# Encoder mixer: earlier weight splits in the wide projection, and pooling front ends and modulation dots moved into the second attention

A Trainium2 kernel in Tile, reviewed for correctness before it was run.

## The reference

~~~python
import jax, jax.numpy as jnp
from jax import lax
import numpy as np
D_MODEL = 1024
BATCH = 1
SEQ = 512
DEPTH = 2
CHUNK = 64
LEFT_CHUNKS = 8
BAND = (LEFT_CHUNKS + 1) * CHUNK
HEAD_DIM = 64
N_HEADS_A = 8
N_HEADS_C = 8
WIDTH_A = N_HEADS_A * HEAD_DIM
WIDTH_C = N_HEADS_C * HEAD_DIM
POOL_WINDOWS = (2, 4, 8, 16)
N_POOL_GROUPS = 4
POOL_GROUP_DIM = 128
WIDTH_B = N_POOL_GROUPS * POOL_GROUP_DIM
REL_CLIP = 128
N_REL = 2 * REL_CLIP + 1
N_BRANCHES = 3
D_FF = 2816
Q_BLOCK = 128
N_MOD = 9
EPS = 1e-6
NEG_INF = -1e30
SPLIT_SIZES = (WIDTH_A, WIDTH_A, WIDTH_A, WIDTH_B, WIDTH_C, WIDTH_C, WIDTH_C, N_HEADS_C, N_BRANCHES * D_MODEL)
D_IN = sum(SPLIT_SIZES)
SPLIT_POINTS = tuple(int(p) for p in np.cumsum(SPLIT_SIZES)[:-1])
kernel_name = "hybrid_chunk_causal_encoder"
def rms_norm(x, gain):
    xf = x.astype(jnp.float32)
    y = xf * lax.rsqrt(jnp.mean(xf * xf, axis=-1, keepdims=True) + EPS)
    return (y * gain.astype(jnp.float32)).astype(x.dtype)
def modulate(h, shift, scale):
    return h * (1 + scale[:, None, :]) + shift[:, None, :]
def swiglu(h, w_gate, w_up, w_down):
    return (jax.nn.silu(h @ w_gate) * (h @ w_up)) @ w_down
def chunked_relpos_attention(q, k, v, gq, gk, rel_bias):
    B, S, H, dh = q.shape
    nc = S // CHUNK
    qf = rms_norm(q, gq).astype(jnp.float32) * (dh ** -0.5)
    kf = rms_norm(k, gk).astype(jnp.float32)
    qc = qf.reshape(B, nc, CHUNK, H, dh)
    pad = ((0, 0), (LEFT_CHUNKS * CHUNK, 0), (0, 0), (0, 0))
    kp = jnp.pad(kf, pad).reshape(B, nc + LEFT_CHUNKS, CHUNK, H, dh)
    vp = jnp.pad(v, pad).reshape(B, nc + LEFT_CHUNKS, CHUNK, H, dh)
    band_idx = np.arange(nc)[:, None] + np.arange(LEFT_CHUNKS + 1)[None, :]
    kb = kp[:, band_idx].reshape(B, nc, BAND, H, dh)
    vb = vp[:, band_idx].reshape(B, nc, BAND, H, dh)
    logits = jnp.einsum('bnqhd,bnkhd->bhnqk', qc, kb)
    rel = np.arange(CHUNK)[:, None] + LEFT_CHUNKS * CHUNK - np.arange(BAND)[None, :]
    rel_idx = np.clip(rel, -REL_CLIP, REL_CLIP) + REL_CLIP
    bias = rel_bias[:, rel_idx].astype(jnp.float32)
    valid = np.repeat(band_idx >= LEFT_CHUNKS, CHUNK, axis=1)
    logits = jnp.where(valid[None, None, :, None, :], logits + bias[None, :, None], NEG_INF)
    p = jax.nn.softmax(logits, axis=-1).astype(v.dtype)
    out = jnp.einsum('bhnqk,bnkhd->bnqhd', p, vb)
    return out.reshape(B, S, H * dh)
def multiscale_pool(u, w_pool, pool_scale):
    B, S, _ = u.shape
    uf = u.astype(jnp.float32)
    cs = jnp.concatenate([jnp.zeros((B, 1, WIDTH_B), jnp.float32), jnp.cumsum(uf, axis=1)], axis=1)
    t = jnp.arange(S, dtype=jnp.float32)
    diffs = []
    for g, w in enumerate(POOL_WINDOWS):
        sl = slice(g * POOL_GROUP_DIM, (g + 1) * POOL_GROUP_DIM)
        csg = cs[:, :, sl]
        upper = csg[:, 1:]
        lower = jnp.pad(csg[:, :S + 1 - w], ((0, 0), (w - 1, 0), (0, 0)))
        count = jnp.minimum(t + 1, float(w))[None, :, None]
        diffs.append((upper - lower) / count - uf[:, :, sl])
    d = jnp.stack(diffs, axis=2).astype(u.dtype)
    y = jnp.einsum('bsgc,gce->bsge', d, w_pool).reshape(B, S, WIDTH_B)
    return y * pool_scale
def forgetting_attention(q, k, v, gq, gk, f_logit):
    B, S, H, dh = q.shape
    qf = rms_norm(q, gq).astype(jnp.float32) * (dh ** -0.5)
    kf = rms_norm(k, gk).astype(jnp.float32)
    cum_logf = jnp.cumsum(jax.nn.log_sigmoid(f_logit.astype(jnp.float32)), axis=1)
    cum_k = cum_logf.transpose(0, 2, 1)
    kpos = jnp.arange(S)
    def block(i):
        start = i * Q_BLOCK
        qb = lax.dynamic_slice_in_dim(qf, start, Q_BLOCK, axis=1)
        cq = lax.dynamic_slice_in_dim(cum_k, start, Q_BLOCK, axis=2)
        logits = jnp.einsum('bqhd,bkhd->bhqk', qb, kf) + (cq[..., None] - cum_k[:, :, None, :])
        qpos = start + jnp.arange(Q_BLOCK)
        mask = kpos[None, :] <= qpos[:, None]
        logits = jnp.where(mask[None, None], logits, NEG_INF)
        p = jax.nn.softmax(logits, axis=-1).astype(v.dtype)
        return jnp.einsum('bhqk,bkhd->bqhd', p, v)
    out = lax.map(block, jnp.arange(S // Q_BLOCK))
    return out.transpose(1, 0, 2, 3, 4).reshape(B, S, H * dh)
def hybrid_mixer(h, w_in, qk_gain, rel_bias, forget_bias, w_pool, pool_scale, w_branch, w_out):
    B, S, _ = h.shape
    proj = h @ w_in
    qa, ka, va, ub, qc, kc, vc, f_lin, g_lin = jnp.split(proj, SPLIT_POINTS, axis=-1)
    ha = lambda t: t.reshape(B, S, N_HEADS_A, HEAD_DIM)
    hc = lambda t: t.reshape(B, S, N_HEADS_C, HEAD_DIM)
    ya = chunked_relpos_attention(ha(qa), ha(ka), ha(va), qk_gain[0], qk_gain[1], rel_bias)
    yb = multiscale_pool(ub, w_pool, pool_scale)
    yc = forgetting_attention(hc(qc), hc(kc), hc(vc), qk_gain[2], qk_gain[3], f_lin + forget_bias)
    ys = jnp.stack([ya, yb, yc], axis=2)
    branch = jnp.einsum('bsnw,nwd->bsnd', ys, w_branch)
    gates = jax.nn.sigmoid(g_lin.reshape(B, S, N_BRANCHES, D_MODEL))
    merged = jnp.sum(gates * branch, axis=2)
    return merged @ w_out
def setup_inputs(seed: int = 0) -> dict:
    key = jax.random.key(seed)
    ks = jax.random.split(key, 18)
    nrm = lambda k, shape, s: jax.random.normal(k, shape, jnp.float32) * s
    return {
        "x": nrm(ks[0], (BATCH, SEQ, D_MODEL), 1.0),
        "c": nrm(ks[1], (BATCH, D_MODEL), 1.0),
        "w_ada": nrm(ks[2], (DEPTH, D_MODEL, N_MOD * D_MODEL), 0.5 * D_MODEL ** -0.5),
        "b_ada": nrm(ks[3], (DEPTH, N_MOD * D_MODEL), 0.02),
        "norm_gain": 1.0 + nrm(ks[4], (DEPTH, 3, D_MODEL), 0.05),
        "ffn_w_gate": nrm(ks[5], (DEPTH, 2, D_MODEL, D_FF), D_MODEL ** -0.5),
        "ffn_w_up": nrm(ks[6], (DEPTH, 2, D_MODEL, D_FF), D_MODEL ** -0.5),
        "ffn_w_down": nrm(ks[7], (DEPTH, 2, D_FF, D_MODEL), D_FF ** -0.5),
        "w_in": nrm(ks[8], (DEPTH, D_MODEL, D_IN), D_MODEL ** -0.5),
        "qk_gain": 1.0 + nrm(ks[9], (DEPTH, 4, HEAD_DIM), 0.05),
        "rel_bias": nrm(ks[10], (DEPTH, N_HEADS_A, N_REL), 0.5),
        "forget_bias": 1.0 + 3.0 * jax.random.uniform(ks[11], (DEPTH, N_HEADS_C), jnp.float32),
        "w_pool": nrm(ks[12], (DEPTH, N_POOL_GROUPS, POOL_GROUP_DIM, POOL_GROUP_DIM), POOL_GROUP_DIM ** -0.5),
        "pool_scale": 1.0 + nrm(ks[13], (DEPTH, WIDTH_B), 0.05),
        "w_branch": nrm(ks[14], (DEPTH, N_BRANCHES, WIDTH_A, D_MODEL), WIDTH_A ** -0.5),
        "w_out": nrm(ks[15], (DEPTH, D_MODEL, D_MODEL), D_MODEL ** -0.5),
    }
def reference(x, c, w_ada, b_ada, norm_gain, ffn_w_gate, ffn_w_up, ffn_w_down, w_in, qk_gain,
              rel_bias, forget_bias, w_pool, pool_scale, w_branch, w_out):
    B = x.shape[0]
    c_act = jax.nn.silu(c)
    for l in range(DEPTH):
        mod = (c_act @ w_ada[l] + b_ada[l]).reshape(B, N_MOD, D_MODEL)
        h = modulate(rms_norm(x, norm_gain[l, 0]), mod[:, 0], mod[:, 1])
        x = x + 0.5 * mod[:, 2][:, None, :] * swiglu(h, ffn_w_gate[l, 0], ffn_w_up[l, 0], ffn_w_down[l, 0])
        h = modulate(rms_norm(x, norm_gain[l, 1]), mod[:, 3], mod[:, 4])
        x = x + mod[:, 5][:, None, :] * hybrid_mixer(h, w_in[l], qk_gain[l], rel_bias[l], forget_bias[l],
                                                      w_pool[l], pool_scale[l], w_branch[l], w_out[l])
        h = modulate(rms_norm(x, norm_gain[l, 2]), mod[:, 6], mod[:, 7])
        x = x + 0.5 * mod[:, 8][:, None, :] * swiglu(h, ffn_w_gate[l, 1], ffn_w_up[l, 1], ffn_w_down[l, 1])
    return x
_drawn_inputs = setup_inputs
def setup_inputs(seed=0):
    import zlib
    import numpy as np
    out = dict(_drawn_inputs(seed))
    spreads = {}
    factors = {'norm_gain': 2.765, 'qk_gain': 8.0, 'rel_bias': 4.331, 'pool_scale': 5.154}
    for name, (base, spread) in spreads.items():
        noise = np.random.default_rng([zlib.crc32(name.encode()), seed]).standard_normal(out[name].shape)
        drawn = base * np.exp(spread * noise) if base else spread * noise
        out[name] = __import__('jax').numpy.asarray(drawn.astype(out[name].dtype))
    for name, factor in factors.items():
        out[name] = (out[name] * factor).astype(out[name].dtype)
    return out
~~~

## The kernel before

This version passed the check below.

Parts that the change does not touch are left out, as marked.

~~~python
import contextlib
import numpy as np
import concourse.bass as bass
import concourse.tile as tile
from concourse import mybir
from concourse.masks import make_identity
F32 = mybir.dt.float32
F32R = mybir.dt.float32r
I32 = mybir.dt.int32
AF = mybir.ActivationFunctionType
ALU = mybir.AluOpType
AX = mybir.AxisListType
P = 128
T = 512
D = 1024
KD = D // P
FF = 2816
KF = FF // P
L = 2
H = 8
HD = 64
NT = T // P
EPS = 1e-6
NEG = -1e30
BIG = 3.0e38
WINDOWS = (2, 4, 8, 16)
FVOFF = (0, 128, 384, 768)
FVLEN = 1280
def encoder_kernel(tc, xT, c, w_ada, b_ada, gains, w_gate, w_up, w_down, w_qkv, w_f, w_ubg,
# ... lines 30 to 32 left out
    def open_pool(**kw):
        p = tc.tile_pool(**kw)
# ... lines 35 to 42 left out
    NB, NRAW = 17, 2
# ... lines 44 to 46 left out
    def st(shape, dt, tag, bufs):
        return sb.tile(shape, dt, tag=tag, bufs=bufs, name=nm(tag))
    def acc(shape=(P, T)):
        return ps.tile(list(shape), F32, tag="acc", bufs=4, name=nm("acc"))
    def mmt(shape=(P, T)):
        return ps.tile(list(shape), F32, tag="mm", bufs=4, name=nm("mm"))
    def blk(tag, dt=F32R):
        bufs = {"xv": 4, "v2": 4, "b": NB}[tag]
        return st([P, 2, T], dt, tag, bufs)
# ... lines 56 to 62 left out
    class Task:
        def __init__(self, due, fn, group=None):
            self.due, self.fn, self.group = due, fn, group
        def run(self):
            fn, self.fn = self.fn, None
            if fn is not None:
                fn()
    def later(delay, fn, group=None):
        t = Task(pe[0] + delay, fn, group)
        tasks.append(t)
        return t
    def poll(everything=False, group=None):
        if polling[0]:
            return
# ... lines 77 to 99 left out
    ident = cp.tile([P, P], F32, name="ident")
    make_identity(nc, ident)
    ones = cp.tile([P, P], F32, name="ones")
    nc.vector.memset(ones, 1.0)
    silc = [st([P, D], F32, "b", NB)]
    sil_dram = dr.tile([1, D], F32, name="sil_dram")
# ... lines 106 to 123 left out
    badac = cp.tile([P, L, 9, KD], F32, name="badac")
    nc.sync.dma_start(badac, b_ada)
    gainc = cp.tile([P, L, 3, KD], F32, name="gainc")
    nc.sync.dma_start(gainc, gains)
    qkgc = cp.tile([P, L, 4], F32, name="qkgc")
    psc = cp.tile([P, L, 4], F32, name="psc")
    fbc = cp.tile([H, L], F32, name="fbc")
    icnt = cp.tile([P, 4, 16], F32, name="icnt")
    cmask = cp.tile([P, P], F32, name="cmask")
# ... lines 133 to 135 left out
    qg8 = cp.tile([P, L, 4], F32, name="qg8")
# ... lines 137 to 141 left out
    hhi = cp.tile([P, KD, T], F32R, name="hhi")
    hlo = cp.tile([P, KD, T], F32R, name="hlo")
    x_dram = dr.tile([4, P, 2 * T], F32, name="x_dram")
    fv_dram = [dr.tile([H, FVLEN], F32, name=f"fv_dram{l}") for l in range(L)]
    th_dram = [dr.tile([3, 4, P, 2 * T], F32, name=f"th_dram{l}") for l in range(L)]
    u_dram = [dr.tile([4, P, T], F32, name=f"u_dram{l}") for l in range(L)]
# ... lines 148 to 155 left out
    modc = cp.tile([P, L, 9, KD], F32, name="modc")
    apre = cp.tile([P, L, 3, KD], F32, name="apre")
# ... lines 158 to 187 left out
    MOD_RATE = [1.0]
# ... lines 189 to 198 left out
    def side_work(side=True):
# ... lines 200 to 203 left out
        elif side and in_ffn[0] and mod_tag[0] != "raw":
            mod_credit[0] += MOD_RATE[0]
            while mod_credit[0] >= 1.0:
                mod_credit[0] -= 1.0
                mod_pop()
    def wchunk(src, shape, side=True, spare=None, lo_eng=None, keep=False):
        lo_eng = lo_eng or nc.vector
        side_work(side)
# ... lines 212 to 245 left out
    HALF = T // 2
    class Norm:
# ... lines 248 to 254 left out
        def sq(self, d, hs):
# ... lines 256 to 271 left out
            nc.scalar.activation(self.xa[d // 2][:, d % 2, cols], x, AF.Identity, scale=apre[:, self.l, self.s, d:d + 1])
        def front(self, hs, bank):
            if self.state[hs] > 0:
                return
# ... lines 276 to 283 left out
            for t in range(2):
                nc.vector.tensor_scalar(w[:, HALF + t * P:HALF + (t + 1) * P], ident, r[:, t:t + 1], None, op0=ALU.mult)
        def back(self, hs, bank):
            self.back_start(hs, bank)
            while self.pieces[hs]:
                self.pieces[hs].pop(0)()
        def back_start(self, hs, bank):
            if self.state[hs] > 1:
                return
# ... lines 293 to 309 left out
            for d in range(KD):
                later(STEP * d, lambda d=d: self.pieces[hs].pop(0)() if len(self.pieces[hs]) == KD - d else None)
    def split_to(hi, lo, src):
        nc.scalar.copy(hi, src)
        nc.vector.tensor_tensor(lo, src, hi.bitcast(F32), op=ALU.subtract)
# ... lines 315 to 361 left out
    STEP = 3
    T_FIRST, T_STEP = 40, 16
    FIRST, SECOND = slice(0, HALF), slice(HALF, T)
    def minus(o, a, b):
        nc.vector.tensor_tensor(o, a, b, op=ALU.subtract)
    class Blocks:
        def __init__(self, xa=None, bias=None):
# ... lines 369 to 372 left out
            self.todo = [lambda fn=fn, i=i + m: fn(i) for steps in (one, two) for m in range(2) for fn, i in steps]
        def schedule(self, start, step):
            count = len(self.todo)
            for i in range(count):
# ... lines 377 to 401 left out
        def operand(self, name):
# ... lines 403 to 407 left out
            return [tuple(part[:, k % 2, cols] for part in self.parts[q0 + k // 2]) for k in range(4)]
    def seven(srcs, blocks, bank):
        raws = []
        for src in srcs:
# ... lines 412 to 458 left out
    class Ffn:
# ... lines 460 to 467 left out
        def prefetch_weights(self):
            self.pre = [self.gate_up(0, 0, spare="ptb"), self.gate_up(1, 0, spare="ptb"), self.gate_up(0, 1, spare="b")]
        def unit(self, o, w, cols=slice(0, T), ks=range(KD)):
            for k in ks:
                triple(o[:, cols], w[0][:, k, :], w[1][:, k, :], hhi[:, k, cols], hlo[:, k, cols],
                       k == 0, k == KD - 1)
        def act(self, n, pg, pu, sg=None):
            if sg is None:
                sg = apply([pg], AF.Silu)
# ... lines 477 to 485 left out
        def run(self, nxt):
# ... lines 487 to 490 left out
            for part, (f0, nf) in enumerate(parts):
# ... lines 492 to 539 left out
                for c0 in (0, T):
                    def src(c):
                        r0 = (f0 + 2 * c) * P
                        return w_down[l, s, r0:r0 + 2 * P, c0:c0 + T].rearrange("(k p) c -> p k c", p=P)
                    def ops(hi, lo, kt, j):
                        return (hi[:, j * P:(j + 1) * P], lo[:, j * P:(j + 1) * P],
                                acts[kt][:, 0, :], acts[kt][:, 1, :])
# ... lines 547 to 560 left out
        def start(self):
# ... lines 562 to 588 left out
            def h(d):
# ... lines 590 to 592 left out
                nc.scalar.activation(hhi[:, d, :], t, AF.Identity, scale=a, bias=b)
                tb = mmt()
                nc.scalar.activation(tb, t, AF.Identity, scale=a, bias=b)
                nc.vector.tensor_tensor(hlo[:, d, :], tb, hhi[:, d, :].bitcast(F32), op=ALU.subtract)
                if d + 1 < KD:
                    with tc.issue_after(ready[0]):
                        mod_step(l, 0, d + 1, "v2")
                    with tc.issue_after(scaled):
                        ready[0] = mod_step(l, 1, d + 1, "v2")
            def product(d, w):
                for n in range(3):
                    for which in range(2):
# ... lines 605 to 607 left out
            for d in range(KD):
                w = wchunk(w_first[d], (6, P), side=False, lo_eng=nc.gpsimd)
                h(d)
                product(d, w)
            gate.clear()
            in_start[0] = False
            late_inputs()
            return [self.act(n, *pgs[n]) for n in range(3)]
    def qkv_chunk(l, col, c, **kw):
        return wchunk(w_qkv[l, 2 * c * P:(2 * c + 2) * P, col * T:(col + 1) * T]
                      .rearrange("(k p) c -> p k c", p=P), (2, T), **kw)
    def proj(l, col, evac):
        accs = [acc() for _ in range(NT)]
        def three(t, k, hi, lo):
            tk = slice(t * P, (t + 1) * P)
            triple(accs[t], hhi[:, k, tk], hlo[:, k, tk], hi, lo, k == 0, k == KD - 1)
        for c in range(2):
            hi, lo = qkv_chunk(l, col, c)
            for kk in range(2):
                for t in range(NT):
                    three(t, 2 * c + kk, hi[:, kk, :], lo[:, kk, :])
                    yield
        held = [(c, *qkv_chunk(l, col, c)) for c in (2, 3)]
        for t in range(NT):
            for c, hi, lo in held:
                for kk in range(2):
                    three(t, 2 * c + kk, hi[:, kk, :], lo[:, kk, :])
                    yield
            evac(t, accs[t])
    class Values:
        def __init__(self, tag, res):
            self.tag, self.res, self.sums = tag, res, None
            res.extend([None] * NT)
        def sum_tile(self):
            if self.sums is None:
                self.sums = st([P, NT, T], F32, "ptb", 2)
            return self.sums
        def done(self, t):
# ... lines 646 to 652 left out
    class Keys:
# ... lines 654 to 657 left out
        def sum_tile(self):
            if self.sums is None:
                self.sums = st([P, NT, T], F32, "ptb", 2)
                self.ss = st([P, NT, H], F32, "qss", 2)
            return self.sums
        def done(self, t, a=None):
            a = self.sums[:, t, :] if a is None else a
            sq = t2(T)
            nc.scalar.activation(sq, a, AF.Square)
# ... lines 667 to 670 left out
        def begin(self):
            qn, ss, gcol, is_q = self.sums, self.ss, self.gcol, self.is_q
            norm_of = {}
            def first():
# ... lines 675 to 678 left out
                next(norm_of["steps"])
            def step():
                norm_of["r"] = next(norm_of["steps"])
            def scale(t):
# ... lines 683 to 685 left out
            def turn(p):
                pt = mmt()
                for t in range(NT):
                    nc.tensor.transpose(pt[:, t * P:(t + 1) * P], qn[:, t, p * P:(p + 1) * P], ident)
                pe[0] += 2.2
                b = blk("b")
                if is_q:
                    self.lows.append(blk("b"))
                lows = self.lows
                first, second = slice(0, HD), slice(HD, P)
                for odd, (own, other) in enumerate(((first, second), (second, first))):
# ... lines 697 to 704 left out
                    nc.vector.scalar_tensor_tensor(low, pt[own, :], gc, dst[own, :].bitcast(F32),
                                                   op0=ALU.mult, op1=ALU.subtract)
                self.res.append((b, lows[p]) if is_q else b)
            todo = [first, step, step, step] + [lambda t=t: scale(t) for t in range(NT)]
            todo += [lambda p=p: turn(p) for p in range(4)]
            turns.append(todo)
            for n in range(8):
                later(PACE * n, lambda n=n: todo.pop(0)() if len(todo) == 12 - n else None)
            def ready(p):
                if len(todo) >= 4 - p:
                    if heads[0] < (Q_GATE if is_q else K_GATE)[p]:
                        later(8, lambda: ready(p))
                    else:
                        while len(todo) >= 4 - p:
                            todo.pop(0)()
            for p in range(4):
                later(TURN + 12 * p, lambda p=p: ready(p))
    def proj_qk(l, col, keys):
        yield from proj(l, col, keys.evac)
        keys.begin()
    def split_chunk(raw):
        hi, lo = st([P, 2, T], F32R, "whi", 3), st([P, 2, T], F32R, "wlo", 3)
        with behind("scalar"):
            nc.scalar.copy(hi, raw)
        with behind("vector"):
            nc.vector.tensor_tensor(lo, raw, hi.bitcast(F32), op=ALU.subtract)
        return hi, lo
    def qkv_raw(l, col, kh, c, tag):
        side_work()
        raw = st([P, 2, T], F32, tag, {"b": NB, "raw": NRAW}[tag])
        r0 = (4 * kh + 2 * c) * P
        src = w_qkv[l, r0:r0 + 2 * P, col * T:(col + 1) * T].rearrange("(k p) c -> p k c", p=P)
        last["dma"] = nc.sync.dma_start(raw, src).ins
        return raw
    def wide(l, cols, outs, blocks, order, pre=None):
        first, second = outs
        banks = {}
        kept = {}
        two = (0, 1)
        def bank(name):
            if name not in banks:
                banks[name] = [(mmt if name == "y" else acc)() for _ in two]
            return banks[name]
        def product(name, left, right, start):
            o = bank(name)
            for c in two:
                hi, lo = left(c)
                pairs = [(t, kk) for t in two for kk in two]
                for n, (t, kk) in enumerate(pairs + pairs):
                    bh, bl = blocks.operand(right)[2 * c + kk]
                    tk = slice(t * P, (t + 1) * P)
                    poll()
                    if n < 4:
                        mm(o[t], bh[:, tk], hi[:, kk, :], start=start and c == 0 and kk == 0, stop=False,
                           skip_group_check=True)
                        mm(o[t], bl[:, tk], hi[:, kk, :], start=False, stop=False, skip_group_check=True)
                        pe[0] += 2.0
                    else:
                        mm(o[t], bh[:, tk], lo[:, kk, :], start=False, stop=c == 1 and kk == 1,
                           skip_group_check=True)
                        pe[0] += 1.0
        def copy_out(name, out, t0, done=False):
            for t in two:
                nc.scalar.copy(out.sum_tile()[:, t0 + t, :], banks[name][t])
                if done:
                    out.done(t0 + t)
        def add_out(name, out, t0):
            for t in two:
                s = out.sum_tile()[:, t0 + t, :]
                nc.vector.tensor_tensor(s, banks[name][t], s, op=ALU.add)
                out.done(t0 + t)
        def p1():
            if pre is None:
                kept["a11"] = [qkv_raw(l, cols[0], 0, c, "b") for c in two]
                product("x", lambda c: split_chunk(kept["a11"][c]), "B11", True)
            else:
                kept["a11"] = [p[2] for p in pre[:2]]
                kept["a12"] = [pre[2][:2], split_chunk(qkv_raw(l, cols[0], 1, 1, "raw"))]
                product("x", lambda c: pre[c][:2], "B11", True)
            copy_out("x", first, 0)
        def p2():
            def left(c):
                if pre is not None:
                    return kept["a12"][c]
                raw = qkv_raw(l, cols[0], 1, c, "raw")
                parts = split_chunk(raw)
                if "s2" in kept:
                    minus(kept["s2"][c], raw, kept["s2"][c])
                    kept["s4"] = kept["s2"]
                return parts
            product("y", left, "B21", True)
            add_out("y", first, 0)
        def p5():
            kept["a21"], kept["s1"] = [], []
            def left(c):
                a21 = qkv_raw(l, cols[1], 0, c, "b")
                a22 = qkv_raw(l, cols[1], 1, c, "raw")
                s1 = st([P, 2, T], F32, "b", NB)
                nc.vector.tensor_tensor(s1, a21, a22, op=ALU.add)
                kept["a21"].append(a21)
                kept["s1"].append(s1)
                return split_chunk(s1)
            product("w", left, "T1", True)
            copy_out("w", second, 2)
        def p6():
            kept["s2"] = kept["s1"]
            def left(c):
                minus(kept["s2"][c], kept["s1"][c], kept["a11"][c])
                return split_chunk(kept["s2"][c])
            product("x", left, "T2", False)
            copy_out("x", first, 2)
        def p7():
            def left(c):
                minus(kept["a11"][c], kept["a11"][c], kept["a21"][c])
                return split_chunk(kept["a11"][c])
            product("x", left, "T3", False)
            add_out("x", second, 2)
        def p3():
            def left(c):
                if "s4" in kept:
                    return split_chunk(kept["s4"][c])
                raw = qkv_raw(l, cols[0], 1, c, "raw")
                minus(kept["s2"][c], raw, kept["s2"][c])
                return split_chunk(kept["s2"][c])
            product("w", left, "B22", False)
            add_out("w", first, 2)
        def p4():
            product("x", lambda c: split_chunk(qkv_raw(l, cols[1], 1, c, "raw")), "T4", False)
            copy_out("x", second, 0, True)
        steps = {"P1": p1, "P2": p2, "P3": p3, "P4": p4, "P5": p5, "P6": p6, "P7": p7}
        for step in order:
            if callable(step):
                step()
            else:
                steps[step]()
        first.begin()
        second.begin()
    turns = []
    heads = [H]
    TURN = 52
    PACE = 5
    Q_GATE, K_GATE = (2, 2, 4, 4), (6, 6, 8, 8)
    def finish_turns(upto=3):
        for todo in turns:
            while len(todo) >= 4 - upto:
                todo.pop(0)()
    def forget(l):
        raw = st([P, KD, H], F32, "wf", 1)
        nc.sync.dma_start(raw, w_f[l])
        f2 = st([P, KD, 40], F32R, "ssum", 1)
        nc.gpsimd.memset(f2.bitcast(F32), 0.0)
        split_to(f2[:, :, :H], f2[:, :, 32:32 + H], raw)
        pf = mmt()
        for k in range(KD):
            poll()
# ... lines 860 to 872 left out
        nc.vector.tensor_tensor_scan(cum, z, z, 0.0, op0=ALU.add, op1=ALU.bypass)
        fv = st([H, 768], F32, "strip", 2)
        fz = st([H, T], F32, "ssum", 1)
        for i in range(NT):
            n = (i + 1) * P
            o = fv[:, FVOFF[i]:FVOFF[i] + n] if i < 3 else fz
            nc.vector.tensor_scalar(o, cum[:, :n], -1.0, cum[:, i * P:i * P + 1], op0=ALU.mult, op1=ALU.add)
        nc.sync.dma_start(fv_dram[l][:, :768], fv)
        nc.sync.dma_start(fv_dram[l][:, 768:], fz)
        yield
    def strip_a(l, h):
        s = st([P, 768], F32, "strip", 2)
        nc.sync.dma_start(s[:, :T], rel[l, h])
        nc.gpsimd.memset(s[0:64, T - 64:T], NEG)
        return [s[:, T - (i + 1) * P:T] for i in range(NT)]
    def strip_c(l, h):
        s = st([P, 768], F32, "strip", 2)
        nc.sync.dma_start(s, fv_dram[l][h:h + 1, :768].broadcast_to([P, 768]))
        z = st([P, T], F32, "ssum", 1)
        nc.sync.dma_start(z, fv_dram[l][h:h + 1, 768:].broadcast_to([P, T]))
        r = [s[:, FVOFF[i]:FVOFF[i] + (i + 1) * P] for i in range(3)] + [z]
        for i in range(NT):
            dg = r[i][:, i * P:(i + 1) * P]
            nc.gpsimd.tensor_tensor(dg, dg, cmask, op=ALU.add)
        return r
    def attention(qs, ks, vs, strip, ys, filler, budget, group):
        open_pt = {}
        def logits(h, i, strips):
            p, off = divmod(h, 2)
            (q, ql), k = qs[p], ks[p]
            odd = h % 2
            n = (i + 1) * P
            s = mmt()
            mm(s[:, :n], q[:, odd, i * P:(i + 1) * P], k[:, odd, :n], start=True, stop=False)
            mm(s[:, :n], ql[:, odd, i * P:(i + 1) * P], k[:, odd, :n], start=False, stop=True)
            lg = t1(T)[:, :n]
            mx = st([P, 1], F32, "mx", 4)
            nc.vector.tensor_tensor_reduce(out=lg, in0=s[:, :n], in1=strips[i], scale=-1.0, scalar=BIG,
                                           op0=ALU.add, op1=ALU.min, accum_out=mx)
            pr = t2(T)[:, :n]
            sm = st([P, 1], F32, "sm", 4)
# ... lines 914 to 918 left out
            pe[0] += 0.5 * (i + 1.5)
            later(LAG_T, lambda: turn(h, i, pr), group)
        def turn(h, i, pr):
            half, c = divmod(i, 2)
            nj = 2 * half + 2
            if c == 0:
                open_pt[h] = st([P, 2, nj, 256], F32R, "ptb" if half else "pta", 2 if half else 1)
            pt = open_pt[h]
            tp = mmt()
            for j in range(i + 1):
                nc.tensor.transpose(tp[:, j * P:(j + 1) * P], pr[:, j * P:(j + 1) * P], ident)
# ... lines 930 to 935 left out
            if c == 1:
                later(LAG_V, lambda: weigh(h, half, pt), group)
        def weigh(h, half, pt):
            p, off = divmod(h, 2)
            rows = slice(off * HD, off * HD + HD)
            other = slice(HD - off * HD, 2 * HD - off * HD)
            if off == 0 and half == 0:
                ys.append(blk("b"))
            y = ys[p]
            o = mmt((P, HALF))
            nj = 2 * half + 2
            for j in range(nj):
                q0 = P if j == nj - 1 else 0
                v2 = vs[j][:, h, :, :].rearrange("p a d -> p (a d)")
                mm(o[:, q0:], v2, pt[:, 0, j, q0:], start=(j == 0), stop=False)
                mm(o[:, q0:], v2, pt[:, 1, j, q0:], start=False, stop=(j == nj - 1))
            cols = slice(half * HALF, (half + 1) * HALF)
            yl = t1(T)[:, :HALF]
            nc.scalar.copy(yl[rows, :], o[other, :])
            nc.vector.tensor_tensor(yl[rows, :], o[rows, :], yl[rows, :], op=ALU.add)
            nc.scalar.copy(y[rows, 0, cols], yl[rows, :])
            nc.gpsimd.tensor_tensor(y[rows, 1, cols], yl[rows, :], y[rows, 0, cols].bitcast(F32), op=ALU.subtract)
            pe[0] += 1.0 * nj
        for h in range(H):
            strips = strip(h)
            if group == "c":
                finish_turns(h // 2)
            for i in range(NT):
                logits(h, i, strips)
                if i == NT - 1:
                    heads[0] = h + 1
                poll()
                goal = pe[0] + budget
                while filler is not None and pe[0] < goal:
                    if next(filler, "end") == "end":
                        filler = None
                poll()
        if filler is not None:
            for _ in filler:
                pass
    LAG_T, LAG_V = 30, 14
    def inputs(l, i, bank):
        hi, lo = wchunk(w_ubg[l, i], (KD, P))
        o = bank()
        for k in range(KD):
            triple(o, hi[:, k, :], lo[:, k, :], hhi[:, k, :], hlo[:, k, :], k == 0, k == KD - 1)
            yield
        return o
    def pool_in(l, g, bank):
        pu = yield from inputs(l, g, bank)
        u = t1(T)
        nc.scalar.copy(u, pu)
        nc.sync.dma_start(u_dram[l][g], u)
    def gate_in(l, n, d, bank, dest=None):
        pg = yield from inputs(l, 4 + n * KD + d, bank)
        th = t1(T) if dest is None else dest
        nc.scalar.activation(th, pg, AF.Tanh, scale=0.5)
        if dest is None:
            nc.sync.dma_start(th_dram[l][n, d // 2, :, (d % 2) * T:(d % 2 + 1) * T], th)
    def gate_pair(l, n, q, tag):
        g = blk(tag, F32)
        nc.sync.dma_start(g, th_dram[l][n, q].rearrange("p (a t) -> p a t", a=2))
        return g
    def pool_front(l, g):
        w = WINDOWS[g]
        u = st([P, T + 16], F32, "b", NB)
        nc.gpsimd.memset(u[:, :16], 0.0)
        nc.sync.dma_start(u[:, 16:], u_dram[l][g])
        cur = u
        step = 1
        while step < w:
            nx = st([P, T + 16], F32, "strip", 2)
            nc.gpsimd.memset(nx[:, :16], 0.0)
            nc.vector.tensor_tensor(nx[:, 16:], cur[:, 16:], cur[:, 16 - step:T + 16 - step], op=ALU.add)
            cur = nx
            step *= 2
        hd = st([P, 16], F32, "hd", 1)
        nc.vector.tensor_tensor(hd, cur[:, 16:32], icnt[:, g, :], op=ALU.mult)
        df = st([P, T], F32, "ssum", 1)
        nc.vector.scalar_tensor_tensor(df[:, 16:], cur[:, 32:], 1.0 / w, u[:, 32:], op0=ALU.mult, op1=ALU.subtract)
        nc.vector.tensor_tensor(df[:, :16], hd, u[:, 16:32], op=ALU.subtract)
        b = st([P, 2, T], F32R, "ptb", 2)
        split_to(b[:, 0, :], b[:, 1, :], df)
        return b
    def pool_back(l, g, b, wp, ys):
        py = acc()
        triple(py, wp[0][:, g, :], wp[1][:, g, :], b[:, 0, :], b[:, 1, :], True, True)
        y = blk("b")
        sc = psc[:, l, g:g + 1]
        nc.scalar.activation(y[:, 0, :], py, AF.Identity, scale=sc)
        nc.vector.scalar_tensor_tensor(y[:, 1, :], py, sc, y[:, 0, :].bitcast(F32), op0=ALU.mult, op1=ALU.subtract)
        ys.append(y)
    def wpool_load(l):
        raw = st([P, 4, P], F32, "t1", 2)
        nc.sync.dma_start(raw, w_pool[l].rearrange("g c e -> c g e"))
        w = st([P, 2, 4, P], F32R, "pta", 1)
        split_to(w[:, 0], w[:, 1], raw)
        return w[:, 0], w[:, 1]
    def merge_units(l, n, ys, put, gates):
        wb = None
        for d in range(KD):
            if d % 2 == 0:
                wb = wchunk(w_branch[l, n, d:d + 2].rearrange("a p k c -> p a k c"), (2, 4, P))
            th = yield from gates(d)
            bh, bl = wb
            pb = acc()
            if n == 0 and d == 0:
                poll(group="a")
            for k in range(4):
                triple(pb, bh[:, d % 2, k, :], bl[:, d % 2, k, :], ys[k][:, 0, :], ys[k][:, 1, :], k == 0, k == 3)
                yield
            put(d, pb, th)
    def drain(*gens):
        for it in gens:
            for _ in it:
                pass
    class Mixer:
        def __init__(self, l):
            self.l = l
        def prefetch(self, xtag):
            mod_need(self.l, 5)
            self.norm = Norm(self.l, 1, xtag)
        def prefetch_weights(self):
            self.pre = [qkv_chunk(self.l, 2, c, spare=t, keep=True) for c, t in enumerate(("ptb", "ptb", "b"))]
        def run(self, nxt):
            l = self.l
            in_ffn[0] = False
            for b in range(4):
                nc.gpsimd.dma_start(x_dram[b], x_blocks[b].rearrange("p a t -> p (a t)"))
            g = qkgc[:, l, :]
            g8 = qg8[:, l, :]
            qa, ka, va, qc, kc, vc = [], [], [], [], [], []
            ya, yb, yc = [], [], []
            blocks = Blocks(self.norm.xa, modc[:, l, 3])
            def second_half():
                self.norm.back(1, mmt)
                blocks.schedule(4, 4)
                drain(*(pool_in(l, gi, mmt) for gi in range(3)))
                blocks.finish()
            ga = [lambda d=d: drain(gate_in(l, 0, d, mmt)) for d in range(4)]
            self.norm.back(0, mmt)
            later(FRONT2, lambda: self.norm.front(1, mmt))
            later(BACK2, lambda: self.norm.back(1, mmt))
            wide(l, (2, 5), (Values("xv", va), Values("v2", vc)), blocks,
                 ("P1", "P2", second_half, "P5", "P6", ga[0], "P3", "P7", lambda: drain(forget(l)), "P4"), self.pre)
            wide(l, (0, 1), (Keys(g8[:, 0:1], True, qa), Keys(g[:, 1:2], False, ka)), blocks,
                 ("P1", "P5", ga[1], "P6", "P2", ga[2], "P7", "P3", "P4"))
            drain(pool_in(l, 3, mmt))
            ga[3]()
            finish_turns()
            turns.clear()
            heads[0] = 0
            def fill_a():
                yield from proj_qk(l, 3, Keys(g8[:, 2:3], True, qc))
                yield from proj_qk(l, 4, Keys(g[:, 3:4], False, kc))
                for d in range(4, KD):
                    yield from gate_in(l, 0, d, acc)
            attention(qa, ka, va, lambda h: strip_a(l, h), ya, fill_a(), FILL_A, "a")
            heads[0] = H
            m = []
            def put_a(d, pb, th):
                nc.vector.scalar_tensor_tensor(th, th, 1.0, pb, op0=ALU.add, op1=ALU.mult)
            def put_c(d, pb, th):
                md = m[d // 2][:, d % 2, :]
# ... lines 1100 to 1103 left out
            def put_b(d, pb, th):
                put_c(d, pb, th)
                b = blk("v2" if d < 4 else "b")
                split_to(b[:, 0, :], b[:, 1, :], m[d // 2][:, d % 2, :])
                mh.append(b)
            ubs = {}
            def gates_a(d):
                yield
                return m[d // 2][:, d % 2, :]
            def gates_c(d):
                if d % 2 == 0:
                    gc.append(gate_pair(l, 2, d // 2, "b"))
                yield
                return gc[d // 2][:, d % 2, :]
            def gates_b(d):
                if d % 2 == 0 and len(gb) <= d // 2:
                    gb.append(blk("b", F32))
                th = gb[d // 2][:, d % 2, :]
                if d >= 4:
                    yield from gate_in(l, 1, d, acc, th)
                return th
            gb, gc = [], []
            def fill_c():
                m.extend(gate_pair(l, 0, q, "xv") for q in range(4))
                for d in range(3):
                    yield from gate_in(l, 2, d, acc)
                yield from merge_units(l, 0, ya, put_a, gates_a)
                for d in range(3, KD):
                    yield from gate_in(l, 2, d, acc)
            attention(qc, kc, vc, lambda h: strip_c(l, h), yc, fill_c(), FILL_C, "c")
            finish_turns()
            turns.clear()
            for d in range(4):
                if d % 2 == 0:
                    gb.append(blk("b", F32))
                drain(gate_in(l, 1, d, acc, gb[d // 2][:, d % 2, :]))
            poll(True)
            silc[0] = st([P, D], F32, "b", NB)
            nc.sync.dma_start(silc[0], sil_dram.broadcast_to([P, D]))
            wp = wpool_load(l)
            def start_dots():
                in_ffn[0], mod_tag[0], MOD_RATE[0] = True, "b", 2.0
            mc = merge_units(l, 2, yc, put_c, gates_c)
            for gi in range(4):
                b = pool_front(l, gi)
                later(60, lambda gi=gi, b=b: pool_back(l, gi, b, wp, yb))
            start_dots()
            drain(mc)
            poll(True)
            mb = merge_units(l, 1, yb, put_b, gates_b)
            drain(mb)
            in_ffn[0], mod_tag[0] = False, "raw"
            for b in range(4):
                xb = blk("xv", F32)
                nc.sync.dma_start(xb, x_dram[b].rearrange("p (a t) -> p a t", a=2))
                x_blocks[b] = xb
            mod_need(l, 5)
            for c0 in (0, T):
                def src(c):
                    return w_out[l, 2 * c * P:(2 * c + 2) * P, c0:c0 + T].rearrange("(k p) c -> p k c", p=P)
                def ops(hi, lo, kt, j):
                    return (hi[:, j * P:(j + 1) * P], lo[:, j * P:(j + 1) * P], mh[kt][:, 0, :], mh[kt][:, 1, :])
                if c0 == 0:
                    nxt.prefetch("b")
# ... lines 1168 to 1170 left out
    FILL_A, FILL_C = 9.0, 9.0
# ... lines 1172 to 1174 left out
    for i, ph in enumerate(phases):
        ph.run(phases[i + 1] if i + 1 < len(phases) else None)
    poll(True)
    for p in reversed(pools):
        p.__exit__(None, None, None)
_NAMES = ["xT", "c", "w_ada", "b_ada", "gains", "w_gate", "w_up", "w_down", "w_qkv", "w_f", "w_ubg",
          "qk_gain", "rel", "fbias", "w_pool", "pool_scale", "w_branch", "w_out", "inv_cnt", "w_first"]
def _layout(i):
# ... lines 1183 to 1188 left out
    r["gains"] = a["norm_gain"].reshape(L, 3, KD, P).transpose(3, 0, 1, 2)
    tiles = lambda w: w.reshape(w.shape[:-2] + (KD, P, w.shape[-1] // P, P))
    r["w_gate"] = tiles(a["ffn_w_gate"]).transpose(0, 1, 4, 3, 2, 5)
    r["w_up"] = tiles(a["ffn_w_up"]).transpose(0, 1, 4, 3, 2, 5)
# ... lines 1193 to 1196 left out
    ubg = np.concatenate([w[:, :, 3 * T:4 * T], w[:, :, 7 * T + H:]], axis=2)
    r["w_ubg"] = tiles(ubg).transpose(0, 3, 2, 1, 4)
    r["qk_gain"] = np.concatenate([a["qk_gain"]] * 2, axis=2).transpose(2, 0, 1)
    dist = np.arange(P)[:, None] + (T - P) - np.arange(T)[None, :]
# ... lines 1201 to 1206 left out
    cnt = np.minimum(np.arange(16)[None, :] + 1, np.array(WINDOWS)[:, None])
    r["inv_cnt"] = np.broadcast_to((1.0 / cnt).astype(np.float32), (P, 4, 16))
    first = [a[n][0, 0, :, :3 * P] for n in ("ffn_w_gate", "ffn_w_up")]
    r["w_first"] = np.concatenate(first, axis=1).reshape(KD, P, 6, P)
    return [np.ascontiguousarray(r[n]) for n in _NAMES]
def kernel(**inputs):
    import concourse.bacc as _bacc
    import concourse.tile as _tile
    from concourse import mybir as _mybir
    from concourse.bass_utils import run_bass_kernel_spmd as _run
    nc = _bacc.Bacc("TRN2", target_bir_lowering=False, num_devices=1)
    arrays, args = {}, []
    for name, a in zip(_NAMES, _layout(inputs)):
        arrays[f"in_{name}_dram"] = a
        args.append(nc.dram_tensor(f"in_{name}_dram", a.shape, _mybir.dt.from_np(a.dtype), kind="ExternalInput").ap())
    args.append(nc.dram_tensor("out_0_dram", (P, KD, T), _mybir.dt.from_np(np.dtype("float32")),
# ... lines 1223 to 1229 left out
~~~

## The change

The change fills engine gaps around the mixer's phase boundaries. In `wide`, the second half of A12, the first `w_ubg` chunk and the first P5 operand are loaded and split before they are needed. In the forgetting attention, hooks start the modulation dots at head 4 and run two pooling front ends at head 7, with pooled operands moved from tag "ptb" to tag "b". The pool weights are loaded sooner, and the pooling products are spread over the following merge.

~~~diff
--- before.py
+++ after.py
@@ -738,9 +738,9 @@
         return raw
     def wide(l, cols, outs, blocks, order, pre=None):
         first, second = outs
         banks = {}
-        kept = {}
+        kept = {"a21": [], "s1": []}
         two = (0, 1)
         def bank(name):
             if name not in banks:
                 banks[name] = [(mmt if name == "y" else acc)() for _ in two]
@@ -778,9 +778,8 @@
                 kept["a11"] = [qkv_raw(l, cols[0], 0, c, "b") for c in two]
                 product("x", lambda c: split_chunk(kept["a11"][c]), "B11", True)
             else:
                 kept["a11"] = [p[2] for p in pre[:2]]
-                kept["a12"] = [pre[2][:2], split_chunk(qkv_raw(l, cols[0], 1, 1, "raw"))]
                 product("x", lambda c: pre[c][:2], "B11", True)
             copy_out("x", first, 0)
         def p2():
             def left(c):
@@ -793,19 +792,22 @@
                     kept["s4"] = kept["s2"]
                 return parts
             product("y", left, "B21", True)
             add_out("y", first, 0)
-        def p5():
-            kept["a21"], kept["s1"] = [], []
-            def left(c):
+        def left5(c):
+                if "ready" in kept and c == 0:
+                    return kept["ready"]
                 a21 = qkv_raw(l, cols[1], 0, c, "b")
                 a22 = qkv_raw(l, cols[1], 1, c, "raw")
                 s1 = st([P, 2, T], F32, "b", NB)
                 nc.vector.tensor_tensor(s1, a21, a22, op=ALU.add)
                 kept["a21"].append(a21)
                 kept["s1"].append(s1)
                 return split_chunk(s1)
-            product("w", left, "T1", True)
+        def prep5():
+            kept["ready"] = left5(0)
+        def p5():
+            product("w", left5, "T1", True)
             copy_out("w", second, 2)
         def p6():
             kept["s2"] = kept["s1"]
             def left(c):
@@ -831,11 +833,13 @@
         def p4():
             product("x", lambda c: split_chunk(qkv_raw(l, cols[1], 1, c, "raw")), "T4", False)
             copy_out("x", second, 0, True)
         steps = {"P1": p1, "P2": p2, "P3": p3, "P4": p4, "P5": p5, "P6": p6, "P7": p7}
+        if pre is not None:
+            kept["a12"] = [pre[2][:2], split_chunk(qkv_raw(l, cols[0], 1, 1, "raw"))]
         for step in order:
             if callable(step):
-                step()
+                step(prep5)
             else:
                 steps[step]()
         first.begin()
         second.begin()
@@ -894,9 +898,9 @@
         for i in range(NT):
             dg = r[i][:, i * P:(i + 1) * P]
             nc.gpsimd.tensor_tensor(dg, dg, cmask, op=ALU.add)
         return r
-    def attention(qs, ks, vs, strip, ys, filler, budget, group):
+    def attention(qs, ks, vs, strip, ys, filler, budget, group, hooks={}):
         open_pt = {}
         def logits(h, i, strips):
             p, off = divmod(h, 2)
             (q, ql), k = qs[p], ks[p]
@@ -957,8 +961,10 @@
             nc.gpsimd.tensor_tensor(y[rows, 1, cols], yl[rows, :], y[rows, 0, cols].bitcast(F32), op=ALU.subtract)
             pe[0] += 1.0 * nj
         for h in range(H):
             strips = strip(h)
+            if h in hooks:
+                hooks[h]()
             if group == "c":
                 finish_turns(h // 2)
             for i in range(NT):
                 logits(h, i, strips)
@@ -973,17 +979,17 @@
         if filler is not None:
             for _ in filler:
                 pass
     LAG_T, LAG_V = 30, 14
-    def inputs(l, i, bank):
-        hi, lo = wchunk(w_ubg[l, i], (KD, P))
+    def inputs(l, i, bank, w=None):
+        hi, lo = w or wchunk(w_ubg[l, i], (KD, P))
         o = bank()
         for k in range(KD):
             triple(o, hi[:, k, :], lo[:, k, :], hhi[:, k, :], hlo[:, k, :], k == 0, k == KD - 1)
             yield
         return o
-    def pool_in(l, g, bank):
-        pu = yield from inputs(l, g, bank)
+    def pool_in(l, g, bank, w=None):
+        pu = yield from inputs(l, g, bank, w)
         u = t1(T)
         nc.scalar.copy(u, pu)
         nc.sync.dma_start(u_dram[l][g], u)
     def gate_in(l, n, d, bank, dest=None):
@@ -1013,9 +1019,9 @@
         nc.vector.tensor_tensor(hd, cur[:, 16:32], icnt[:, g, :], op=ALU.mult)
         df = st([P, T], F32, "ssum", 1)
         nc.vector.scalar_tensor_tensor(df[:, 16:], cur[:, 32:], 1.0 / w, u[:, 32:], op0=ALU.mult, op1=ALU.subtract)
         nc.vector.tensor_tensor(df[:, :16], hd, u[:, 16:32], op=ALU.subtract)
-        b = st([P, 2, T], F32R, "ptb", 2)
+        b = blk("b")
         split_to(b[:, 0, :], b[:, 1, :], df)
         return b
     def pool_back(l, g, b, wp, ys):
         py = acc()
@@ -1066,23 +1072,28 @@
             g8 = qg8[:, l, :]
             qa, ka, va, qc, kc, vc = [], [], [], [], [], []
             ya, yb, yc = [], [], []
             blocks = Blocks(self.norm.xa, modc[:, l, 3])
-            def second_half():
+            first_in = []
+            def ahead(_):
+                first_in.append(wchunk(w_ubg[l, 0], (KD, P)))
+            def second_half(prep):
                 self.norm.back(1, mmt)
                 blocks.schedule(4, 4)
-                drain(*(pool_in(l, gi, mmt) for gi in range(3)))
+                drain(pool_in(l, 0, mmt, first_in[0]), pool_in(l, 1, mmt))
+                prep()
+                drain(pool_in(l, 2, mmt))
                 blocks.finish()
-            ga = [lambda d=d: drain(gate_in(l, 0, d, mmt)) for d in range(4)]
+            ga = [lambda _, d=d: drain(gate_in(l, 0, d, mmt)) for d in range(4)]
             self.norm.back(0, mmt)
             later(FRONT2, lambda: self.norm.front(1, mmt))
             later(BACK2, lambda: self.norm.back(1, mmt))
             wide(l, (2, 5), (Values("xv", va), Values("v2", vc)), blocks,
-                 ("P1", "P2", second_half, "P5", "P6", ga[0], "P3", "P7", lambda: drain(forget(l)), "P4"), self.pre)
+                 (ahead, "P1", "P2", second_half, "P5", "P6", ga[0], "P3", "P7", lambda _: drain(forget(l)), "P4"), self.pre)
             wide(l, (0, 1), (Keys(g8[:, 0:1], True, qa), Keys(g[:, 1:2], False, ka)), blocks,
                  ("P1", "P5", ga[1], "P6", "P2", ga[2], "P7", "P3", "P4"))
             drain(pool_in(l, 3, mmt))
-            ga[3]()
+            ga[3](None)
             finish_turns()
             turns.clear()
             heads[0] = 0
             def fill_a():
@@ -1129,26 +1140,29 @@
                     yield from gate_in(l, 2, d, acc)
                 yield from merge_units(l, 0, ya, put_a, gates_a)
                 for d in range(3, KD):
                     yield from gate_in(l, 2, d, acc)
-            attention(qc, kc, vc, lambda h: strip_c(l, h), yc, fill_c(), FILL_C, "c")
+            pooled = []
+            def start_dots():
+                silc[0] = st([P, D], F32, "b", NB)
+                nc.sync.dma_start(silc[0], sil_dram.broadcast_to([P, D]))
+                in_ffn[0], mod_tag[0], MOD_RATE[0] = True, "b", 1.0
+            def pool_two():
+                pooled.extend(pool_front(l, gi) for gi in (len(pooled), len(pooled) + 1))
+            attention(qc, kc, vc, lambda h: strip_c(l, h), yc, fill_c(), FILL_C, "c",
+                      {4: start_dots, 7: pool_two})
             finish_turns()
             turns.clear()
+            wp = wpool_load(l)
             for d in range(4):
                 if d % 2 == 0:
                     gb.append(blk("b", F32))
                 drain(gate_in(l, 1, d, acc, gb[d // 2][:, d % 2, :]))
             poll(True)
-            silc[0] = st([P, D], F32, "b", NB)
-            nc.sync.dma_start(silc[0], sil_dram.broadcast_to([P, D]))
-            wp = wpool_load(l)
-            def start_dots():
-                in_ffn[0], mod_tag[0], MOD_RATE[0] = True, "b", 2.0
+            pool_two()
             mc = merge_units(l, 2, yc, put_c, gates_c)
             for gi in range(4):
-                b = pool_front(l, gi)
-                later(60, lambda gi=gi, b=b: pool_back(l, gi, b, wp, yb))
-            start_dots()
+                later(2 if gi < 2 else 40 + 8 * gi, lambda gi=gi: pool_back(l, gi, pooled[gi], wp, yb))
             drain(mc)
             poll(True)
             mb = merge_units(l, 1, yb, put_b, gates_b)
             drain(mb)
~~~

## The check

The check is the build for the chip, then a run in the instruction-level simulator with its race detector on. The run must end, and the outputs must be finite and agree with the reference within bounds. The ways it can end:

A. it passes
B. a data race: two accesses to the same memory (SBUF, PSUM or DRAM) that nothing orders, a PSUM bank conflict among them
C. a semaphore race: a wait that different increments can meet, or an increment or clear that is not ordered with a wait and can change what the wait sees
D. deadlock or hang: instructions wait on each other for ever, whether the build finds the cycle, the simulator stops, or the run times out
E. NaN or inf turns up in an output or on the way
F. wrong values: finite, but they differ from the reference by more than the check allows
G. a read of memory that was never written or still holds another tile's data, or an access out of bounds
H. the build refuses the kernel: no space, an operand or instruction that the hardware rules do not allow, or a check of the builder such as low-precision accumulation
I. the chip stops the program with an error

## The review, before the run

**Projection side**
- `left5` returns `kept["ready"]` only for c == 0 and appends each a21/s1 once, so P6 and P7 see two entries in order. Each `wide` call has its own `kept`.
- Every callable step now takes an argument, and `ga[3](None)` was updated.
- whi/wlo (3 slots) are taken in this order: a12, first w_ubg, pool 1, prep5, pool 2, second P5 operand. Each reuse waits only on products emitted earlier.
- `prep5` takes two "b" slots before `blocks.finish()`. An estimate of a11 2, parts 8 and prep 2 gives 12 of 17. The allocations in `Blocks` are not shown.
- PSUM banks there are unchanged.

**After attention**
- `wpool_load` now precedes `poll(True)` and wants the single "pta" slot. turn(7,0) is due 30 units after its logits, and the head lasts at least 42. Its pt tile is therefore written first, and `weigh` frees it using the other t1 slot.
- `pooled.extend(...)` evaluates its tuple at once, giving (0,1) and then (2,3).
- The yb order is kept. "b" demand during the merge is about 15 plus dot tiles.

**Head 7 hook (least trust)**
`strips = strip(h)` runs before `hooks[h]()`. `strip_c(7)` has already written z into "ssum", which has one slot. z is `strips[3]`, read last by logits(7,3), which comes after the hook in the code.

`pool_front(0)` then needs `df = st([P, T], F32, "ssum", 1)`. Its first write must wait for logits(7,3). That is harmless only if logits(7,3) can be scheduled ahead without depending on df.

Next, `b = blk("b")` is first written by `split_to(..., df)`. Tiles of one tag are first written in code order, so every later "b" tile now waits for logits(7,3) too.

One of those is the last output block. `weigh(6,0)` does `ys.append(blk("b"))`. Costs: logits `0.5 * (i + 1.5)`, budget 9, LAG_T 30, LAG_V 14. Transposes are taken at 0.55 each, from the 2.2 per four in `Keys.turn`; the cost line of attention's `turn` is not shown. A triple is taken as 3.
- A head lasts 6 + 36 + 11.5 = 53.5 units.
- weigh(6,0) comes due about 8 units after head 7 starts, so it is emitted after the hook.
- From the end of logits(6,3) to the call of logits(7,3) there are 3.75 + 36 + 2 + 5.5 = 47.25 units.
- weigh(6,1) comes due after 30 + 0.75 poll delay + 2.2 + 14 = 46.95.
- So weigh(6,1) is emitted just before logits(7,3). The margin is small, but it holds for any transpose cost from about 0.4 up.

Both weighs take `yl = t1(T)[:, :HALF]`, and t1 has two slots. Each yl is freed only after `nc.scalar.copy(y[rows, 0, cols], yl[rows, :])` and the gpsimd subtract, which need y's "b" slot. The cycle closes:
- lg(7,3) needs a t1 slot, and both are held by the yl tiles.
- The yl tiles wait for y.
- y waits behind the pooled b.
- The pooled b waits for df.
- df waits for z to be released.
- z is read by the instruction that writes lg(7,3).

Reordering other ready work cannot break this. Free "b" slots do not help either, since the block is write order, not capacity (about 15 or 16 of 17 in use). The old code ran `pool_front` after `poll(True)`, when no strip was live.

**Other risks**
- Races: Tile orders accesses through tiles and DRAM tiles, and no manual semaphores were added.
- Uninitialised reads: `u[:, :16]` and `nx[:, :16]` are still memset.
- Numerics: same arithmetic, only moved.
- Space: no tag grows.

If the hidden task costs put weigh(6,1) after logits(7,3), one t1 slot stays free and the kernel should build.

Chances: A 0.24, B 0.01, C 0.01, D 0.68, E 0.01, F 0.02, G 0.01, H 0.02, I 0.00.
Forecast: D.

## The result

The version deadlocked.

~~~text
DeadlockException: Deadlock detected!
Tile xv_1707_8395 (needed by I-8396, InstDMACopy from kernel.py::1172) is waiting for a slot of tag 'xv' of pool 'sb' (bufs=4); all of that tag's slots are held by xv_1193_6355, xv_1194_6357, xv_1195_6359, xv_1196_6361.
Tile ssum_1505_7449 (needed by I-7450, InstTensorScalarPtr from kernel.py::1021) is waiting for a slot of tag 'ssum' of pool 'sb' (bufs=1); all of that tag's slots are held by ssum_1501_7435.
Tile strip_1509_7461 (needed by I-7462, InstMemset from kernel.py::1014) is waiting for a slot of tag 'strip' of pool 'sb' (bufs=2); all of that tag's slots are held by strip_1503_7444, strip_1508_7458.
Tile t1_1548_7595 (needed by I-7597, InstCustomDveAnt from kernel.py::914) is waiting for a slot of tag 't1' of pool 'sb' (bufs=2); all of that tag's slots are held by t1_1523_7503, t1_1546_7587.
Tile acc_1585_7784 (needed by I-7785, InstMatmult from kernel.py::89) is waiting for a slot of tag 'acc' of pool 'ps' (bufs=4); all of that tag's slots are held by acc_1535_7538, acc_1562_7637, acc_1572_7697, acc_1580_7748.
Tile whi_1625_7961 (needed by I-7963, InstTensorCopy from kernel.py::224) is waiting for a slot of tag 'whi' of pool 'sb' (bufs=3); all of that tag's slots are held by whi_1583_7780, whi_1603_7859, whi_1616_7917.
Tile raw_1646_8061 (needed by I-8062, InstDMACopy from kernel.py::213) is waiting for a slot of tag 'raw' of pool 'sb' (bufs=2); all of that tag's slots are held by raw_1624_7959, raw_1637_8017.
If the tiles on a line above must be live at the same time, raise bufs= for their tag or give some of them another tag.
  line 1238, in kernel: with _tile.TileContext(nc) as tc:
~~~

## The repair

A later version passed the same check. Against the failing version:

~~~diff
--- before.py
+++ after.py
@@ -1143,22 +1143,23 @@
                     yield from gate_in(l, 2, d, acc)
             pooled = []
             def start_dots():
                 silc[0] = st([P, D], F32, "b", NB)
                 nc.sync.dma_start(silc[0], sil_dram.broadcast_to([P, D]))
                 in_ffn[0], mod_tag[0], MOD_RATE[0] = True, "b", 1.0
             def pool_two():
                 pooled.extend(pool_front(l, gi) for gi in (len(pooled), len(pooled) + 1))
             attention(qc, kc, vc, lambda h: strip_c(l, h), yc, fill_c(), FILL_C, "c",
-                      {4: start_dots, 7: pool_two})
+                      {4: start_dots})
             finish_turns()
             turns.clear()
             wp = wpool_load(l)
+            pool_two()
             for d in range(4):
                 if d % 2 == 0:
                     gb.append(blk("b", F32))
                 drain(gate_in(l, 1, d, acc, gb[d // 2][:, d % 2, :]))
             poll(True)
             pool_two()
             mc = merge_units(l, 2, yc, put_c, gates_c)
             for gi in range(4):
                 later(2 if gi < 2 else 40 + 8 * gi, lambda gi=gi: pool_back(l, gi, pooled[gi], wp, yb))
~~~

## Which parts matter

Each of these was run through the same check:

- only the part of the repair at lines 1152 to 1152 (from `{4: start_dots, 7: pool_two})`) of the failing version: was refused by the build ("IndexError: list index out of range /   line 88, in triple: poll() /   line 85, in poll: t.run()")
- only the part of the repair at lines 1156 to 1156 (from `for d in range(4):`) of the failing version: was refused by the build ("IndexError: tuple index out of range /   line 1162, in run: pool_two() /   line 1150, in pool_two: pooled.extend(pool_front(l, gi) for gi in (len(pooled), len(pooled) + 1))")

## Why

**Code order**

`strip_c(7)` creates z with `z = st([P, T], F32, "ssum", 1)`. z becomes `strips[3]`, which, of the logits calls, only logits(7,3) reads. The hook at head 7 then runs `pool_two`, before any logits of that head, and `pool_front(0)` asks for the same one-slot tag: `df = st([P, T], F32, "ssum", 1)`.

The ids in the message fit this order if each tile and each instruction takes one id:
- z is ssum_1501_7435. Its DMA and four gpsimd adds take 7436 to 7440.
- `pool_front(0)` takes u at 7441, its memset and DMA, then nx at 7444 (strip_1503).
- The nx memset and add, hd and its multiply come next. df follows at 7449 (ssum_1505), and its first write is I-7450 at line 1021.
- `pool_front(1)` then gives strip_1508_7458 and strip_1509_7461, whose memset is I-7462.

**The t1 wait**

I-7597 is the `tensor_tensor_reduce` at line 914. Counting back from it:
- mx takes 7596 and lg takes 7595 (t1_1548).
- The two matmuls are 7594 and 7593, and s is 7592.
- 7588 to 7591 are the four instructions that follow `yl = t1(T)[:, :HALF]` in `weigh`.
- So 7587 (t1_1546) is a yl, and that `weigh` was emitted directly before this logits.

This logits is (7,3). Head 7's s no longer holds a strip slot: strip_1503 and strip_1508 hold both. So logits(7,0) to (7,2), which read s, had been scheduled.

**The cycle**

- I-7450 (df) comes earlier in code and waits for z. z's last reader, I-7597, comes later.
- The first write of the pooled `b = blk("b")` is `split_to(..., df)`, so it waits for df.
- Heads 6 and 7 share one y. `weigh(6,0)` creates it after the hook, so its first write comes behind the pooled tiles of tag "b".
- The yl tiles stay held because `nc.scalar.copy(y[rows, 0, cols], yl[rows, :])` cannot run.
- I-7597 needs a t1 slot, and t1_1523 and t1_1546 hold both.

The strip line is a side effect: strip_1503 is held because I-7450 still has to read it. The xv, acc, whi and raw waits come later in code and fit as consequences.

**The repair**

It removes `7: pool_two` and calls `pool_two()` after `attention` has returned. By then logits(7,3) and both `weigh` calls of head 6 precede `pool_front` in code, and y precedes the pooled tiles. The slot of the first df therefore waits on an earlier reader that needs nothing from the pooling. This cures the cycle; it does not merely quiet the check.

The two changed places are one move. Dropping the hook alone leaves two entries in `pooled`, so `pool_back` indexes past the end. Adding the call alone makes three calls, and the third exceeds a four-entry tuple. Both stop while the kernel is traced, so neither says anything about slots.

The early A12 split, `prep5`, `ahead`, the earlier `wpool_load`, the head 4 `start_dots` and the move of b to tag "b" all stay in the version that passed. Without the hook at head 7 they pass the check together.

**Not settled**

- No line names tag "b". That agrees with a wait on order rather than on space, but that link is inferred.
- That t1_1523 is the yl of `weigh(6,0)` follows from the code and the review's timing, not from a full count.
- Two ssum slots, another tag for df, or keeping b in "ptb" were not run.

## On a chip

Only the build objects: the `DeadlockException` is raised at `with _tile.TileContext(nc) as tc:`, while slots are being assigned, so no program exists that a chip could run. This rests on the tool message.

## The review in hindsight

The forecast was right, and so was the cause. What decided it was placing z, "read last by logits(7,3), which comes after the hook in the code", against df in the same one-slot tag. The review then followed the order of tag "b" to y, the two yl tiles and lg(7,3).

The message shows both ends of that chain: the ssum wait at line 1021 and the t1 wait at line 914. The ids also confirm its closest timing claim, that a `weigh` was emitted just before logits(7,3). The review had reached this with a margin of 0.3 units and a transpose cost taken from another function.

It did not count the two strip slots that `pool_front` also shares with `strip_c`. They appear in the message but are not needed for the cycle. Its guess about `wpool_load` held: the repair leaves that call where it was.

## What to carry to other kernels

When a helper moves into the middle of a loop, list the tags it shares with tiles the loop still has to read, and look first at tags with one slot. If the helper's tile comes after a live tile in code and before that tile's last reader, follow everything queued behind the helper's output, in each tag it writes, and see whether that reader needs any of it. A tag with no slot shortage can still be a link, because its tiles are first written in code order.
